# A change to a kernel

A Trainium2 kernel in raw Bass. Each change is traced through the code before it is run; then its result is given, and at the end why.

## The inputs

From the reference program:

~~~python
D_MODEL = 1024
BATCH = 1
SEQ = 256
DEPTH = 1
N_HEADS = 8
HEAD_DIM = 64
ATTN_WIDTH = N_HEADS * HEAD_DIM
ROPE_THETA = 10000.0
MOBA_BLOCK = 256
MOBA_TOPK = 3
Q_CHUNK = 64
SSM_GROUP_SIZE = 16
SSM_GROUPS = 32
SSM_WIDTH = SSM_GROUPS * SSM_GROUP_SIZE
SSM_STATE = 64
DT_MIN = 0.001
DT_MAX = 0.1
IN_WIDTH = SSM_WIDTH + 3 * ATTN_WIDTH + 2 * D_MODEL
N_EXPERTS = 32
TOP_K = 4
D_FF = D_MODEL
SWIGLU_ALPHA = 1.702
SWIGLU_LIMIT = 7.0
MOE_BLOCK = 128
NORM_EPS = 1e-6
NEG_INF = -1e30
DEPTH_2 = 2
N_MIXERS = 2
EPS = 1e-6
NEG_INF_2 = -1e30
MIX_WIDTH = D_MODEL
TOK_WIDTH = 3 * MIX_WIDTH // 4
MEM_WIDTH = MIX_WIDTH // 4
DILATED_GROUPS = ((128, 1), (512, 4), (2048, 16))
ATT_HEAD_DIM = 64
ATT_HEADS = TOK_WIDTH // ATT_HEAD_DIM
HEADS_PER_GROUP = ATT_HEADS // len(DILATED_GROUPS)
BAND_BLOCK = 64
REL_BUCKETS = 32
REL_MAX_DIST = 1024
DN_HEAD_DIM = 128
DN_HEADS = TOK_WIDTH // DN_HEAD_DIM
DN_CONV = 5
DN_CHUNK = 64
MEM_LEN = 256
MEM_HEADS = 4
_drawn_inputs = setup_inputs
def setup_inputs(seed=0):
    out = dict(first_inputs(seed))
    for name, value in second_inputs(seed + 1).items():
        if name != "x":
            out[name + "_2"] = value
    return out
def setup_inputs(seed=0):
    import zlib
    import numpy as np
    out = dict(_drawn_inputs(seed))
    spreads = {}
    factors = {'ssm_lam_re': 64.0,
     'b_gate': 8.0,
     'b_up': 8.0,
     'b_down': 8.0,
     'ssm_b_re': 2.752,
     'ssm_c_re': 5.182,
     'ssm_c_im': 3.054}
    for name, (base, spread) in spreads.items():
        noise = np.random.default_rng([zlib.crc32(name.encode()), seed]).standard_normal(out[name].shape)
        drawn = base * np.exp(spread * noise) if base else spread * noise
        out[name] = jnp.asarray(drawn.astype(out[name].dtype))
    for name, factor in factors.items():
        out[name] = (out[name] * factor).astype(out[name].dtype)
    return out
~~~

## The kernel

This version passes the check below. Parts that the changes do not touch are left out, as marked.

~~~python
from contextlib import ExitStack
import numpy as np
import concourse.bass as bass
from concourse import mybir
P = 128
D = 1024
SEQ = 256
TT = SEQ // P
KD = D // P
EPS = 1e-6
NEG = -1e30
HEADS, HD = 8, 64
# ... lines 13 to 17 left out
E, TOPK, CAP = 32, 4, 64
# ... lines 19 to 21 left out
TW, MW = 768, 256
GROUPS = ((128, 1), (512, 4), (2048, 16))
ATT_HEADS, HPG = 12, 4
BUCKETS, MAX_DIST = 32, 1024
# ... lines 26 to 32 left out
def shape_constants():
# ... lines 34 to 64 left out
    main = np.ascontiguousarray(np.concatenate(cols, 1))
# ... lines 66 to 88 left out
def block_kernel(nc, A, out, names):
# ... lines 90 to 92 left out
    def sem(name):
        return ctx.enter_context(nc.semaphore(name))
# ... lines 95 to 98 left out
    def cols_bc(ap, n):
        return bass.AP(ap.tensor, ap.offset, [list(d) for d in ap.ap] + [[0, n]])
    def rows_bc(ap, n):
        return bass.AP(ap.tensor, ap.offset, [list(ap.ap[0]), [0, n]] + [list(d) for d in ap.ap[1:]])
    class Ordered:
        def __init__(self, eng, own):
            self.eng, self.own, self.n, self.told, self.base = eng, own, 0, {}, None
        def __call__(self, ins, tells=None):
            if tells is None:
                self.n += 1
                ins.then_inc(self.own, 1)
                self.eng.wait_ge(self.own, self.n if self.base is None else self.base + self.n)
# ... lines 111 to 115 left out
    with ctx:
        CON = sb("constants", A["k_main"].shape[1])
        X = sb("x_res", TT * D)
# ... lines 119 to 121 left out
        x3 = X[:, :].rearrange("p (t d) -> p t d", t=TT)
# ... lines 123 to 126 left out
        def bank(b, n=1, rows=P):
            return PS[0:rows, b * 512:(b + n) * 512]
        def ar(at, n, rows=P):
            return AR[0:rows, at:at + n]
        def sm(at, n, rows=P):
            return SM[0:rows, at:at + n]
        ident = con("ident")
        slot_ready = [sem(f"slot_ready{i}") for i in range(SLOTS)]
        pieces = []
        filled = [0] * SLOTS
        def hold(used, count):
            pieces.append((None, used, count))
            return RING[:, (len(pieces) - 1) % SLOTS * SLOT_W:((len(pieces) - 1) % SLOTS + 1) * SLOT_W]
        def piece(src, used, count):
            pieces.append((src, used, count))
            n = len(pieces) - 1
            filled[n % SLOTS] += 1
            shape = [s for s in src.shape][1:]
            w = int(np.prod(shape))
            v = RING[:, (n % SLOTS) * SLOT_W:(n % SLOTS) * SLOT_W + w]
            if len(shape) > 1:
                v = v.rearrange("p (k n) -> p k n", k=shape[0])
            return n, v, filled[n % SLOTS]
        def arrived(pe, pc):
            n, place, loads = pc
            pe.wait_ge(slot_ready[n % SLOTS], 16 * loads)
            return place
        def by_k(w, c0, c1):
            return w[:, c0:c1].rearrange("(k p) n -> p k n", p=P)
        ada_w = A["ada_w"][0]
        w_in = A["w_in"][0]
        (act_order, dve_order) = (sem(n) for n in (
            "act_order", "dve_order"))
# ... lines 160 to 164 left out
        sq_done, ms_done, rt_done = sem("sq_done"), sem("ms_done"), sem("rt_done")
# ... lines 166 to 170 left out
            sem(n) for n in ("bu_ps", "bu_read", "st_ready", "y_ps", "y_ready", "gel_ready"))
# ... lines 172 to 177 stand in the diff
        pc_ada = [piece(by_k(ada_w, n * 512, n * 512 + 512), ada_ps, n + 1) for n in range(6)]
        pc_in = [piece(by_k(w_in, n * 512, n * 512 + 512), proj_ps, n + 1) for n in range(4)]
        pc_ada2 = [piece(by_k(ada_w, n * 512, n * 512 + 512), ada_ps, 6 + 1 + (n - 6) // 4) for n in range(6, 12)]
        pc_gate = [piece(by_k(w_in, (4 + n) * 512, (5 + n) * 512), gate_ps, TT * (n + 1)) for n in range(4)]
        HELD = hold(mod_ps, 2)
        pc_wa = piece(by_k(A["w_attn_branch"][0], 0, D), out_ps, 1)
# ... lines 184 to 189 stand in the diff
        condrep = ar3(3072, 1024, KD)
        gpre, gpost = ar(4096, D), ar(5120, D)
# ... lines 192 to 213 left out
        adaS = HELD[:, 2048:3072]
# ... lines 215 to 220 stand in the diff
        cosR, sinR = sm(320, SEQ), sm(576, SEQ)
# ... lines 222 to 224 left out
        def dma(eng, dst, src, s):
            eng.dma_start(dst, src, allow_slow_non_contiguous=True).then_inc(s, 16)
        def row(ap1):
            return bass.AP(ap1.tensor, ap1.offset, [[0, P]] + [list(d) for d in ap1.ap])
        def stream(sp, first, last):
            for n in range(first, last):
                if n >= SLOTS:
                    sp.wait_ge(pieces[n - SLOTS][1], pieces[n - SLOTS][2])
                src = pieces[n][0]
                if src is None:
                    continue
                shape = list(src.shape)[1:]
                v = RING[:, (n % SLOTS) * SLOT_W:(n % SLOTS) * SLOT_W + int(np.prod(shape))]
# ... lines 238 to 243 stand in the diff
            for g in range(2):
# ... lines 245 to 249 left out
            for n, a in enumerate(("ssm_c_re", "ssm_c_im")):
# ... lines 251 to 256 stand in the diff
            dma(pool, gpre, row(A["mix_pre_g"][0]), mod_in)
            dma(pool, gpost, row(A["mix_post_g"][0]), mod_in)
        def sp_first(sp):
# ... lines 260 to 262 left out
            sp.wait_ge(ssm_in, 16 * 5)
            sp.wait_ge(rope_in, 16)
            stream(sp, 2, FIRST)
        def act_s0(act, o):
# ... lines 267 to 276 left out
            o(act.activation(cosR, cosR, ACT.Sin))
# ... lines 278 to 283 stand in the diff
        def act_tables(act, o, h):
# ... lines 285 to 291 left out
        def quarter_on(dve, o, outp, x, tmp):
# ... lines 293 to 298 stand in the diff
            dve.wait_ge(rope_in, 16)
# ... lines 300 to 382 left out
                m.then_inc(ada_ps, 1)
# ... lines 384 to 389 stand in the diff
                    pe.wait_ge(bc_ev, n - 1)
# ... lines 391 to 395 left out
        def act_rms(act, o, srcs, junk, n):
            for t in range(TT):
                o(act.activation(junk, srcs[t], ACT.Square, accum_out=ssq[:, t:t + 1]), sq_done if t == TT - 1 else None)
            act.wait_ge(ms_done, n)
            o(act.activation(rms, rms, ACT.Sqrt), rt_done)
        def dve_rms(dve, o, n, width=D):
            dve.wait_ge(sq_done, n)
# ... lines 403 to 409 stand in the diff
        D_BASE = 4 * (TURNS.index("delta") + 1)
        def pe_turn(pe, src3, which):
            for t in range(TT):
                pe.wait_ge(nat_ready, TT * TURNS.index(which) + t + 1)
                for b in range(2):
                    for k in range(4):
                        kk = 4 * b + k
                        m = pe.transpose(bank(2 * t + b)[:, k * P:(k + 1) * P], src3[:, t, kk * P:(kk + 1) * P], ident)
                    m.then_inc(turn_ps, 1)
        def act_turned(act, o, dst3, which):
            for t in range(TT):
                for b in range(2):
                    act.wait_ge(turn_ps, turn_base(which) + 2 * t + b + 1)
                    o(act.copy(dst3[:, 4 * b:4 * b + 4, t * P:(t + 1) * P],
                               bank(2 * t + b).rearrange("p (k m) -> p k m", k=4)), turned)
        def pe_after_turn(pe, which):
            pe.wait_ge(turned, turn_base(which) + 4)
# ... lines 427 to 445 left out
        def pe_s2(pe):
# ... lines 447 to 457 left out
            for n in range(2):
                ws = [arrived(pe, pc) for pc in pc_ada2[4 * n:4 * n + 4]]
                for k in range(KD):
                    for j, w in enumerate(ws):
                        m = pe.matmul(bank(n)[32 * j:32 * j + 32, :], cond32[:, k, :], w[:, k, :], start=(k == 0), stop=(k == KD - 1),
                                      tile_position=(0, 32 * j))
                m.then_inc(ada_ps, 1)
        def act_s2(act, o):
# ... lines 466 to 476 left out
            o(act.copy(adaS[:, 0:512], bank(0)), rows_ready)
# ... lines 478 to 483 stand in the diff
                o(dve.tensor_tensor(rtmp, bank(4 + 2 * n, 2).rearrange("p (c s) -> p c s", c=4), rows_bc(sinR, 4), ALU.mult))
# ... lines 485 to 668 left out
        def pe_s5(pe):
# ... lines 670 to 673 left out
            def mod_rows(blocks):
                for n in blocks:
                    j = 32 * (n % 4)
                    one = CON[j:j + 1, names["ones"][0]:names["ones"][0] + P]
# ... lines 678 to 692 stand in the diff
            o(dve.scalar_tensor_tensor(Af, bank(2, 2), 1.0, Af, ALU.add, ALU.add), mod_read)
            o(dve.tensor_tensor(Af, Af, gpre2, ALU.mult))
# ... lines 695 to 708 stand in the diff
        assert SLOTS == 6
        rout_in = sem("rout_in")
        odd_ready = [sem(f"odd_gate_ready{h}") for h in range(2)]
        (mk_ready, pos_ready, wT_ready, bias_in) = (sem(n) for n in (
            "mk_ready", "pos_ready", "wT_ready", "bias_in"))
        ff_ps, x2_ready = sem("ff_ps"), sem("x2_ready")
        class Steps:
            def __init__(self, kind):
                self.p_ready = sem(kind + "_p_ready")
                self.pw_ready = sem(kind + "_pw_ready")
                self.x_ps = sem(kind + "_x_ps")
                self.x_ready = sem(kind + "_x_ready")
                self.pwT_ps = sem(kind + "_pwT_ps")
                self.pwT_ready = sem(kind + "_pwT_ready")
                self.g_ps = sem(kind + "_g_ps")
                self.u_ps = sem(kind + "_u_ps")
                self.gm_ready = sem(kind + "_gm_ready")
                self.sg_ready = sem(kind + "_sg_ready")
                self.a_ready = sem(kind + "_a_ready")
                self.aT_ps = sem(kind + "_aT_ps")
                self.aT_ready = sem(kind + "_aT_ready")
                self.d_ps = sem(kind + "_d_ps")
                self.y_out = sem(kind + "_y_out")
# ... lines 732 to 738 stand in the diff
        rw, rb = ar3(13312, 256, KD), ar(13568, E)
# ... lines 740 to 743 left out
        cnt = ar(14016, E).bitcast(i32)
# ... lines 745 to 751 stand in the diff
        def pool_s6(pool):
# ... lines 753 to 755 left out
            dma(pool, gpre2, row(A["ffn_pre_g"][0]), rout_in)
# ... lines 757 to 766 stand in the diff
            for t in range(TT):
                for k in range(KD):
# ... lines 769 to 774 stand in the diff
            pe.matmul(bank(7)[:, E:2 * E], con("ones"), mk[:, 0, :], start=False, stop=True)
            for t in range(TT):
                m = pe.matmul(bank(7)[:, 2 * E:3 * E], con("ones"), mk[:, t, :], start=(t == 0), stop=(t == 1))
            m.then_inc(router_ps, 1)
            for t in range(TT):
                m = pe.transpose(bank(0, 1, E)[:, t * P:(t + 1) * P], wt[:, t, 0:E], ident)
# ... lines 781 to 787 stand in the diff
                                  start=True, stop=False, skip_group_check=True)
# ... lines 789 to 806 stand in the diff
# ... lines 807 to 812 left out
                o(dve.tensor_scalar(mk[:, t, :], con("experts"), idxf[:, t, 0:1], None, ALU.is_equal))
                for k in range(1, TOPK):
                    o(dve.scalar_tensor_tensor(mk[:, t, :], con("experts"), idxf[:, t, k:k + 1], mk[:, t, :], ALU.is_equal, ALU.add))
# ... lines 816 to 819 left out
            for t in range(TT):
                o(dve.tensor_scalar(wt[:, t, 0:E], con("experts"), idxf[:, t, 0:1], ew[:, t, 0:1], ALU.is_equal, ALU.mult))
                for k in range(1, TOPK):
# ... lines 823 to 829 stand in the diff
# ... lines 830 to 838 left out
        def dve_choose(dve, s, e, r, odd):
# ... lines 840 to 842 left out
            dve.tensor_copy(Ee[odd], ident[0:E, bass.ds(e, 1)].to_broadcast([E, CAP])).then_inc(s.p_ready, 1)
# ... lines 844 to 849 left out
        def dve_glu(dve, s, n):
            dve.wait_ge(s.g_ps, n)
            dve.tensor_scalar(gm, bank(0), LIMIT, None, ALU.min).then_inc(s.gm_ready, 1)
            dve.wait_ge(s.u_ps, n)
# ... lines 854 to 859 left out
        def act_gathered(act, s, n, xT, before=None):
            for b in range(2):
                act.wait_ge(s.x_ps, n * 2 if before is None else before + 1 + b)
                act.copy(xT[:, 4 * b:4 * b + 4, :].rearrange("p k m -> p (k m)"), bank(2 + b)).then_inc(s.x_ready, 1)
        def act_weights(act, s, n, pwT):
            act.wait_ge(s.pwT_ps, n)
            act.copy(pwT, bank(3)[:, 0:SEQ]).then_inc(s.pwT_ready, 1)
# ... lines 867 to 869 left out
        def act_hidden(act, s, n):
            act.wait_ge(s.aT_ps, n)
            act.copy(actT, bank(2)).then_inc(s.aT_ready, 1)
        def act_out(act, s, n):
            act.wait_ge(s.d_ps, n)
            act.copy(Yb, bank(1)).then_inc(s.y_out, 1)
# ... lines 876 to 919 left out
        def pe_main(pe, e, odd, weights):
# ... lines 921 to 924 left out
            pe.wait_ge(main.x_ready, n * 2 + 1)
# ... lines 926 to 935 left out
        def dve_main(dve, e, odd):
            n = e + 1
            dve.wait_ge(main.pwT_ps, n)
            dve_choose(dve, main, e + 1, 0, 1 - odd)
            dve_glu(dve, main, n)
        def pe_further(pe, e, odd, n):
            pe.wait_ge(main.pwT_ready, e + 2)
# ... lines 943 to 955 left out
        def dve_further(dve, e, odd, r, n):
            dve.wait_ge(main.pwT_ps, e + 2)
# ... lines 958 to 969 left out
        def expert_rounds(eng, first_round, extra_round):
            eng.wait_ge(pos_ready, 1)
# ... lines 972 to 978 left out
        def pe_s7(pe):
            def first(i, e, odd):
                def weights(n):
                    for h in range(2):
                        if n == 0:
                            there, before = (odd_ready[h], 0) if odd else (slot_ready[E_SLOT[h]], E_USED[h])
                            pe.wait_ge(there, i * 16 + 16 * (before + 1))
# ... lines 986 to 991 stand in the diff
            pe.wait_ge(main.y_out, E)
# ... lines 993 to 999 left out
        def load_in(sp, name, e, odd=0):
            i = ("w_gate", "w_up", "w_down").index(name)
            w = A[name][0][e:e + 1] if isinstance(e, int) else A[name][0][bass.ds(e, 1)]
            for h in range(2):
                if i < 2:
                    src, dst = w[:, :, h * 512:(h + 1) * 512], (gate_w[odd], up_w)[i][h]
                else:
                    src, dst = w[:, h * 512:(h + 1) * 512, :], down_w[h]
                there = odd_ready[h] if i == 0 and odd else slot_ready[E_SLOT[2 * i + h]]
# ... lines 1009 to 1020 stand in the diff
            def behind(e, i, odd):
                further(sp, e, taken)
                sp.wait_ge(main.u_ps, e + 1)
                sp.wait_ge(extra.s_ps, taken)
                load_in(sp, "w_up", e + 1)
                sp.wait_ge(main.d_ps, e + 1)
# ... lines 1027 to 1033 left out
        def post(dve, o, n, b0, gain, tells, tmp):
            dve_rms(dve, o, n)
            for t in range(TT):
                o(dve.scalar_tensor_tensor(tmp, bank(b0 + 2 * t, 2), rms[:, t:t + 1], gain, ALU.mult, ALU.mult))
# ... lines 1038 to 1071 stand in the diff
                w = A["att_w_out_2"][0]
# ... lines 1073 to 1084 left out
        gA, gB = ar(2048, D), ar(3072, D)
# ... lines 1086 to 1099 stand in the diff
        tmpP = ar(4096, D)
        tmpJ = ar(5120, D)
        PRE = ("attention", "ffn0", "delta", "ffn1")
        def act_pre(act, o, n_rms, k):
            act_rms(act, o, [x3[:, t, :] for t in range(TT)], tmpJ, n_rms)
            act_turned(act, o, hT2, PRE[k])
        def dve_pre(dve, o, n_rms, k, gains):
            dve_rms(dve, o, n_rms)
            dve.wait_ge(gain_in, 16 * gains)
            for t in range(TT):
                o(dve.scalar_tensor_tensor(hn[:, t, :], x3[:, t, :], rms[:, t:t + 1], gA, ALU.mult, ALU.mult), nat_ready)
        def pe_pre(pe, k):
            pe_turn(pe, hn, PRE[k])
            pe_after_turn(pe, PRE[k])
# ... lines 1114 to 1146 stand in the diff
            for t in range(TT):
# ... lines 1148 to 1164 left out
        def pe_ffn(pe, i):
            pe_pre(pe, 2 * i + 1)
            pe.wait_ge(post_done, 2 * (i + 1))
# ... lines 1168 to 1189 left out
        def act_ffn(act, o, i, n_rms):
            act.wait_ge(post_done, 2 * (i + 1))
            act_pre(act, o, n_rms, 2 * i + 1)
            for n in range(11):
                act.wait_ge(gu_ps, 11 * i + n + 1)
                if n >= 2:
                    act.wait_ge(gu_done, 11 * i + n - 1)
                o(act.activation(sil[n % 2], bank(4 + 2 * (n % 2)), ACT.Silu), gu_silu)
            act.wait_ge(dn_ps, 6 * (i + 1))
            act_rms(act, o, [bank(2 * t, 2) for t in range(TT)], tmpJ, n_rms + 1)
        def dve_ffn(dve, o, i, n_rms):
            dve_pre(dve, o, n_rms, 2 * i + 1, 4 * (i + 1))
            for n in range(11):
                dve.wait_ge(gu_silu, 11 * i + n + 1)
                o(dve.tensor_tensor(actF[:, 2 * n:2 * n + 2, :].rearrange("p c s -> p (c s)"), sil[n % 2], bank(5 + 2 * (n % 2)), ALU.mult), gu_done)
            post(dve, o, n_rms + 1, 0, gB, ffn_done, tmpP)
# ... lines 1206 to 1247 stand in the diff
            pe_rows(pe, arrived(pe, pc_at[3]), (2, 3), hT2, KD, proj_ps)
# ... lines 1249 to 1258 left out
            pe.wait_ge(bm_in, 16 * 12)
# ... lines 1260 to 1267 left out
            pe_mem_probs(pe, 0)
# ... lines 1269 to 1275 stand in the diff
                o(act.copy(qkA[:, 4 * n:4 * n + 4, :].rearrange("p c s -> p (c s)"), bank((4, 6, 0)[n], 2)), proj_ev)
# ... lines 1277 to 1290 left out
            act_mem_attention(act, o, 0)
# ... lines 1292 to 1298 stand in the diff
                    n = 4 + 3 * t + g
# ... lines 1300 to 1332 left out
        (onorm_in, on_ready, lev_in, L_ready, t_first, t_ready) = (sem(n) for n in (
# ... lines 1334 to 1352 left out
        LEVELS = 7
        lev_at = names["before"][0]
        levC = CON[:, lev_at:lev_at + LEVELS * 2 * P]
# ... lines 1356 to 1367 left out
        def pool_delta_loads(pool):
            for c in range(CH):
# ... lines 1370 to 1380 stand in the diff
                    masked = 3 * ((LEVELS - 1) * d + n - 1)
# ... lines 1382 to 1387 left out
            dma(pool, onr, row(A["dn_out_norm_2"][0]), onorm_in)
# ... lines 1389 to 1397 stand in the diff
                    pe.matmul(bank(0)[:, t * 24:(t + 1) * 24], hT2[:, k, t * P:(t + 1) * P], w[:, k, 0:24], start=(k == 0), stop=(k == KD - 1))
# ... lines 1399 to 1426 left out
            for b in range(NT):
                if b >= 8:
                    pe.wait_ge(turned, D_BASE + b - 7)
# ... lines 1430 to 1435 left out
            pe.wait_ge(turned, D_BASE + NT)
# ... lines 1437 to 1448 left out
            pe.wait_ge(turned, D_BASE + NT + QT)
# ... lines 1450 to 1462 left out
        def pe_delta(pe, d):
# ... lines 1464 to 1530 left out
            m.then_inc(o_ps, 1)
# ... lines 1532 to 1539 stand in the diff
            def silu(n):
# ... lines 1541 to 1586 left out
            for b in range(3):
                act.wait_ge(turn_ps, D_BASE + NT + QT + b + 1)
                for j in range(4):
# ... lines 1590 to 1596 stand in the diff
            o(act.activation(intra, intra, ACT.Exp), df_exp)
# ... lines 1598 to 1608 left out
            o(act.copy(merge4(wTD), bank(3, 2)[:, 0:DH * P]), uw_ready)
# ... lines 1610 to 1618 stand in the diff
# ... lines 1619 to 1655 left out
            dve.wait_ge(turned, D_BASE + NT + QT)
# ... lines 1657 to 1666 left out
# ... lines 1667 to 1673 stand in the diff
# ... lines 1674 to 1694 left out
            dve.wait_ge(lev_in, 16)
# ... lines 1696 to 1731 left out
        def store_out(sp):
            for t in range(TT):
                sp.wait_ge(ffn_done, 2 + t + 1)
                sp.dma_start(out[0, t * P:(t + 1) * P, :], x3[:, t, :]).then_inc(out_stored, 16)
            sp.wait_ge(out_stored, 16 * TT)
        block = ctx.enter_context(nc.Block())
        @block.sync
# ... lines 1739 to 1752 stand in the diff
# ... lines 1753 to 1755 left out
        def _(act):
# ... lines 1757 to 1761 left out
# ... lines 1762 to 1774 stand in the diff
# ... lines 1775 to 1779 left out
# ... lines 1780 to 1792 stand in the diff
# ... lines 1793 to 1795 left out
# ... lines 1796 to 1802 stand in the diff
# ... lines 1803 to 1805 left out
def kernel(**inputs):
# ... lines 1807 to 1812 left out
    A, fed = {}, {}
    for name, a in arrays.items():
        fed[f"in_{name}"] = a
        A[name] = nc.dram_tensor(f"in_{name}", a.shape, mybir.dt.from_np(a.dtype), kind="ExternalInput").ap()
# ... lines 1817 to 1820 left out
~~~

## The check

Each version is built for the chip and then run in the instruction-level simulator with its race detector on. The run must end, and the outputs must be finite and agree with the reference within bounds. A version can fail by a data race, a semaphore race, a deadlock, NaN or inf, wrong values, a read of memory that it has not written, or a refusal by the build. The simulator fills memory that was never written with NaN and refuses most reads of bytes that still belong to an earlier tile.

## Change 1, to the kernel above

~~~diff
--- before.py
+++ after.py
@@ -172,6 +172,8 @@
         ys_ready = sem("ys_ready")
         (gate_ready, x1_ready) = (sem(n) for n in (
             "gate_ready", "x1_ready"))
+        (hot_in, neg_ready, bv_ready, bv_stored, mem_in, mkv_ps, mem_ready, mkv_ready) = (sem(n) for n in (
+            "hot_in", "neg_ready", "bv_ready", "bv_stored", "mem_in", "mkv_ps", "mem_ready", "mkv_ready"))
         (gate_ps, mod_ps, mod_read, rows_ready, c_in) = (sem(n) for n in ("gate_ps", "mod_ps", "mod_read", "rows_ready", "c_in"))
         (turn_ps, turned, nat_ready, fn_asked, fn_done, proj_ev, out_ps, router_ps) = (sem(n) for n in (
             "turn_ps", "turned", "nat_ready", "fn_asked", "fn_done", "proj_ev", "out_ps", "router_ps"))
@@ -184,6 +186,8 @@
         pc_glu = piece(by_k(A["ssm_w_glu"][0], 0, SW), out_ps, 2)
         pc_ws = piece(by_k(A["w_ssm_branch"][0], 0, D), out_ps, 3)
         pc_out = [piece(by_k(A["w_out"][0], n * 512, n * 512 + 512), out_ps, 3 + n + 1) for n in range(2)]
+        assert hold(mod_ps, 2) is not None
+        pc_mem = [piece(by_k(A["mem_w_kv_2"][i], 0, 2 * MW), mkv_ps, i + 1) for i in range(2)]
         def ar3(at, n, k):
             return ar(at, n).rearrange("p (k m) -> p k m", k=k)
         shm, Am, GTm = ar(0, D), ar(D, D), ar(2 * D, D)
@@ -215,6 +219,16 @@
         gel, sglu, ysT = ar3(10240, 1024, SQ), ar3(11264, 1024, SQ), ar3(12288, 1024, SQ)
         mgd, mtmp = ar3(16384, 2048, TT), ar(18432, 1024)
         mgT = ar3(6144, 2048, KD)
+        hotS, relS = ar(18432, 3 * 2 * SEQ, BUCKETS + 1), ar(19968, ATT_HEADS, BUCKETS + 1)
+        bvS = ar(20480, 2 * SEQ)
+        mem_nat = ar3(20480, 2048, TT)
+        mem_T = [ar3(8192, 2048, KD), ar3(14336, 2048, KD)]
+        kvNow = ar(21504, 1024)
+        kvKept = CON[:, names["before"][0]:names["before"][0] + 1024]
+        def kv_of(x):
+            return x[:, 0:512].rearrange("p (c s) -> p c s", c=2), x[:, 512:1024].rearrange("p (t n) -> p t n", t=TT)
+        kvM = [ar(4096 + 1024 * i, 1024) for i in range(2)]
+        mem_g = sm(1136, 2 * KD).rearrange("p (i k) -> p i k", i=2)
         c_col, cond = sm(0, KD), sm(8, KD)
         (lam_re, lam_im, dt_c, mag, th, frq, tc, lbr, lbi, cr, ci, den, fhi, flo) = (sm(16 + 16 * n, SJ) for n in range(14))
         dcol, ssq, rms = sm(256, SQ), sm(260, TT), sm(262, TT)
@@ -238,6 +252,29 @@
                 if len(shape) > 1:
                     v = v.rearrange("p (k n) -> p k n", k=shape[0])
                 sp.dma_start(v, src).then_inc(slot_ready[n % SLOTS], 16)
+        bv_dram = nc.dram_tensor("band_bias", [ATT_HEADS, 2 * SEQ], f32, kind="Internal").ap()
+        def pool_bias_loads(pool):
+            pool.wait_ge(neg_ready, 1)
+            dma(pool, hotS, A["k_hot"], hot_in)
+            dma(pool, relS[0:BUCKETS, :], A["rel_bias_2"], hot_in)
+        def pool_bias_store(pool):
+            pool.wait_ge(bv_ready, 3)
+            for g in range(3):
+                dma(pool, bv_dram[HPG * g:HPG * (g + 1), :], bvS[32 * g:32 * g + HPG, :], bv_stored)
+            pool.wait_ge(bv_stored, 16 * 3)
+        def dve_bias(dve, o):
+            o(dve.memset(relS, NEG), neg_ready)
+        def pe_bias(pe):
+            pe.wait_ge(hot_in, 32)
+            for g in range(3):
+                m = pe.matmul(bank(7)[32 * g:32 * g + HPG, :], relS[:, HPG * g:HPG * g + HPG], hotS[:, g * 2 * SEQ:(g + 1) * 2 * SEQ],
+                              start=True, stop=True, tile_position=(0, 32 * g))
+            m.then_inc(router_ps, 1)
+            pe.wait_ge(bv_ready, 3)
+        def act_bias(act, o):
+            act.wait_ge(router_ps, 1)
+            for g in range(3):
+                o(act.copy(bvS[32 * g:32 * g + HPG, :], bank(7)[32 * g:32 * g + HPG, :]), bv_ready)
         def pool_s0(pool):
             for s, a in ((lam_re, "ssm_lam_re"), (lam_im, "ssm_lam_im")):
                 dma(pool, s, A[a][0].rearrange("(j g) s -> (g s) j", g=2), par_in)
@@ -251,6 +288,8 @@
                 dma(pool, craw[n], A[a][0].rearrange("(q r) c s -> (r c) q s", q=SQ), ssm_in)
             dma(pool, dcol, A["ssm_d"][0].rearrange("(q p) -> p q", p=P), ssm_in)
             dma(pool, sinR.bitcast(i32), row(A["positions"][0]), rope_in)
+            pool_bias_loads(pool)
+            dma(pool, mem_g, A["mem_norm_2"].rearrange("i (k p) -> p i k", p=P), mem_in)
             dma(pool, x3, A["x"][0].rearrange("(t p) d -> p t d", p=P), x_in)
             for n, d in enumerate((shm, Am, GTm)):
                 dma(pool, d, row(A["ada_b"][0][n * D:(n + 1) * D]), mod_in)
@@ -278,6 +317,7 @@
             o(act.activation(sinR, sinR, ACT.Sin), rope_tab)
             act.wait_ge(x_in, 16)
             act_rms(act, o, [x3[:, t, :] for t in range(TT)], hT[:, 0:4, :].rearrange("p k m -> p (k m)"), 1)
+            act_bias(act, o)
             for n in range(4):
                 act.wait_ge(bc_ps, n + 1)
                 o(act.copy(BC[n], bank(6 + n % 2).rearrange("p (q m) -> p q m", q=SQ)), bc_ev)
@@ -293,6 +333,7 @@
             o(dve.tensor_scalar(tmp, x, 0.25, None, ALU.is_gt))
             return dve.scalar_tensor_tensor(outp, x, 0.25, tmp, ALU.add, ALU.subtract)
         def dve_s0(dve, o):
+            dve_bias(dve, o)
             dve.wait_ge(cond_silu, 1)
             o(dve.tensor_copy(condrep, cols_bc(cond, P)))
             o(dve.tensor_copy(cond32, cols_bc(cond, 32)), cond_ready)
@@ -384,6 +425,7 @@
         def pe_s0(pe):
             pe.wait_ge(cond_ready, 1)
             pe_ada(pe, pc_ada, 0)
+            pe_bias(pe)
             for n in range(4):
                 pe.wait_ge(bc_ready, n + 1)
                 if n >= 2:
@@ -403,7 +445,7 @@
             o(dve.tensor_scalar(rms, ssq, 1.0 / width, EPS, ALU.mult, ALU.add), ms_done)
             dve.wait_ge(rt_done, n)
             o(dve.reciprocal(rms, rms))
-        TURNS = ("mixer", "merged", "experts", "memory0", "attention", "ffn0", "memory1", "delta", "ffn1")
+        TURNS = ("mixer", "merged", "memory", "experts", "attention", "ffn0", "delta", "ffn1")
         NT, QT, OT = 9, 6, 3
         def turn_base(which):
             return 4 * TURNS.index(which) + (NT + QT + OT if which == "ffn1" else 0)
@@ -478,6 +520,7 @@
             o(act.copy(adaS[0:64, 512:1024], bank(1)[0:64, :]), rows_ready)
         def dve_s2(dve, o):
             dve.wait_ge(rope_tab, 1)
+            dve.wait_ge(bv_stored, 16 * 3)
             for n, (raw, dst) in enumerate(((qraw, qT), (kraw, kT))):
                 dve.wait_ge(rot_ps, n + 1)
                 o(dve.tensor_tensor(dst, raw.rearrange("p (c s) -> p c s", c=4), rows_bc(cosR, 4), ALU.mult))
@@ -678,15 +721,35 @@
                     m = pe.matmul(bank(n % 4), one, adaS[j:j + 1, n // 4 * 512:(n // 4 + 1) * 512], start=True, stop=True, tile_position=(j, 0))
                 m.then_inc(mod_ps, 1)
             pe_rows(pe, arrived(pe, pc_out[0]), (4, 6), mgT, KD, out_ps)
+            pe_turn(pe, mem_nat, "memory")
+            pe_after_turn(pe, "memory")
             mod_rows(range(4))
             pe_rows(pe, arrived(pe, pc_out[1]), (5, 7), mgT, KD, out_ps)
             pe.wait_ge(mod_read, 1)
             mod_rows(range(4, 6))
+            pe_kv(pe, 0)
+        def pe_kv(pe, i):
+            w = arrived(pe, pc_mem[i])
+            pe.wait_ge(mem_ready, 2)
+            for c in range(2):
+                for k in range(KD):
+                    pe.matmul(bank(2)[:, c * SEQ:(c + 1) * SEQ], w[:, k, c * P:(c + 1) * P], mem_T[i][:, k, :], start=(k == 0), stop=(k == KD - 1))
+            for t in range(TT):
+                for k in range(KD):
+                    m = pe.matmul(bank(3)[:, t * MW:(t + 1) * MW], mem_T[i][:, k, t * P:(t + 1) * P], w[:, k, MW:2 * MW],
+                                  start=(k == 0), stop=(k == KD - 1))
+            m.then_inc(mkv_ps, 1)
+        def act_kv(act, o, i):
+            act.wait_ge(mkv_ps, i + 1)
+            o(act.copy(kvM[i], bank(2, 2)), mkv_ready)
         def dve_s5(dve, o):
             dve.wait_ge(out_ps, 3)
             for t in range(TT):
                 o(dve.tensor_tensor(mtmp, sgs[:, t, :], bank(4 + 2 * t, 2), ALU.mult))
                 o(dve.tensor_tensor(mgd[:, t, :], mgd[:, t, :], mtmp, ALU.add), nat_ready)
+            dve_rms(dve, o, 2)
+            for t in range(TT):
+                o(dve.tensor_scalar(mem_nat[:, t, :], mem_nat[:, t, :], rms[:, t:t + 1], None, ALU.mult), nat_ready)
             dve.wait_ge(rout_in, 16 * 7)
             dve.wait_ge(mod_ps, 1)
             o(dve.tensor_tensor(Bf, Bf, bank(0, 2), ALU.add))
@@ -695,14 +758,17 @@
             dve.wait_ge(mod_ps, 2)
             o(dve.tensor_tensor(GTf, GTf, bank(0, 2), ALU.add))
             o(dve.tensor_tensor(GTf, GTf, gpost2, ALU.mult))
-            dve_rms(dve, o, 2)
+            dve_rms(dve, o, 3)
             for t in range(TT):
                 o(dve.scalar_tensor_tensor(mtmp, bank(4 + 2 * t, 2), rms[:, t:t + 1], GTm, ALU.mult, ALU.mult))
                 o(dve.tensor_tensor(x3[:, t, :], x3[:, t, :], mtmp, ALU.add), x1_ready)
         def act_s5(act, o):
             act_turned(act, o, mgT, "merged")
+            act.wait_ge(mem_in, 32)
+            act_rms(act, o, [mem_nat[:, t, :] for t in range(TT)], ar(10240, D), 2)
+            act_turned(act, o, mem_T[0], "memory")
             act.wait_ge(out_ps, 5)
-            act_rms(act, o, [bank(4 + 2 * t, 2) for t in range(TT)], ar(10240, D), 2)
+            act_rms(act, o, [bank(4 + 2 * t, 2) for t in range(TT)], ar(10240, D), 3)
         FIRST = len(pieces)
         E_SLOT = [(FIRST + i) % SLOTS for i in range(SLOTS)]
         E_USED = [filled[s] for s in E_SLOT]
@@ -732,7 +798,7 @@
                 self.s_ps = sem(kind + "_s_ps")
         main, extra = Steps("first"), Steps("further")
         Bf, Af, GTf = ar(0, D), ar(D, D), ar(12288, D)
-        gpre2, gpost2 = ar(11264, D), ar(4096, D)
+        gpre2, gpost2 = ar(11264, D), ar(19456, D)
         odd_gate = [ar(0, SLOT_W), ar(8192, SLOT_W)]
         h2 = ar3(6144, 2048, TT)
         h2T = ar3(8192, 2048, KD)
@@ -745,7 +811,7 @@
         wT = ar(14048, SEQ, E)
         bgs, bus, bds = ar(14336, FF, E), ar(15360, FF, E), ar(16384, D, E)
         Psel, Pw = ar3(17408, 256, TT), ar3(17664, 256, TT)
-        PwT, Ee = [ar(17920, SEQ), ar(5648, SEQ)], [ar(18176 + CAP * n, CAP, E) for n in range(2)]
+        PwT, Ee = [ar(17920, SEQ), ar(14048, SEQ)], [ar(18176 + CAP * n, CAP, E) for n in range(2)]
         XT = ar3(18432, 1024, KD)
         XTf, PwTf = ar3(16384, 1024, KD), ar(13312, SEQ)
         gm, um, sg, act_, actT, Yb = (ar(19456 + 512 * n, 512) for n in range(6))
@@ -757,10 +823,19 @@
             dma(pool, gpost2, row(A["ffn_post_g"][0]), rout_in)
             dma(pool, rw, A["router_w"][0].rearrange("(k p) e -> p k e", p=P), rout_in)
             dma(pool, rb, row(A["router_b"][0]), rout_in)
+            pool.wait_ge(nat_ready, 2 * TT)
+            dma(pool, mem_nat, A["mem_2"][0].rearrange("(t p) d -> p t d", p=P), mem_in)
+            pool.wait_ge(turned, turn_base("memory") + 4)
+            for i in (1, 0):
+                pool.tensor_tensor(mem_T[i], mem_T[0], cols_bc(mem_g[:, i, :], SEQ), ALU.mult).then_inc(mem_ready, 1)
             pool.wait_ge(x1_ready, 1)
-            for d, a in ((bgs, "b_gate"), (bus, "b_up"), (bds, "b_down")):
+            dma(pool, bds, A["b_down"][0], bias_in)
+            pool.wait_ge(bias_in, 16)
+            pool.wait_ge(mkv_ps, 2)
+            for d, a in ((bgs, "b_gate"), (bus, "b_up")):
                 dma(pool, d, A[a][0], bias_in)
         def pe_s6(pe):
+            pe.wait_ge(mkv_ready, 1)
             pe_turn(pe, h2, "experts")
             pe_after_turn(pe, "experts")
             pe.wait_ge(rout_in, 16 * 7)
@@ -769,6 +844,7 @@
                     m = pe.matmul(bank(6)[:, t * E:(t + 1) * E], h2T[:, k, t * P:(t + 1) * P], rw[:, k, :],
                                   start=(k == 0), stop=(k == KD - 1))
             m.then_inc(router_ps, 1)
+            pe_kv(pe, 1)
             pe.wait_ge(mk_ready, 1)
             pe.matmul(bank(7)[:, 0:E], con("before"), mk[:, 0, :], start=True, stop=True)
             pe.matmul(bank(7)[:, E:2 * E], con("before"), mk[:, 1, :], start=True, stop=False)
@@ -781,7 +857,7 @@
             m.then_inc(router_ps, 1)
             pe.wait_ge(wT_ready, 1)
             pe.wait_ge(pos_ready, 1)
-            pe.wait_ge(bias_in, 48)
+            pe.wait_ge(bias_in, 16)
             for t in range(TT):
                 for d in range(2):
                     m = pe.matmul(bank(4 + 2 * t + d), wT[:, t * P:(t + 1) * P], bds[:, d * 512:(d + 1) * 512],
@@ -789,18 +865,20 @@
             m.then_inc(extra.s_ps, 1)
         def act_s6(act, o):
             act.wait_ge(x1_ready, 2)
-            act_rms(act, o, [x3[:, t, :] for t in range(TT)], ar(10240, D), 3)
+            act_rms(act, o, [x3[:, t, :] for t in range(TT)], ar(10240, D), 4)
+            act_kv(act, o, 0)
             act_turned(act, o, h2T, "experts")
             act.wait_ge(fn_asked, 1)
             o(act.activation(ew, ew, ACT.Exp), fn_done)
-            act.wait_ge(router_ps, 3)
+            act_kv(act, o, 1)
+            act.wait_ge(router_ps, 4)
             o(act.copy(wT, bank(0, 1, E)[:, 0:SEQ]), wT_ready)
         def dve_s6(dve, o):
-            dve_rms(dve, o, 3)
+            dve_rms(dve, o, 4)
             for t in range(TT):
                 o(dve.scalar_tensor_tensor(h2[:, t, :], x3[:, t, :], rms[:, t:t + 1], Af, ALU.mult, ALU.mult))
                 o(dve.tensor_tensor(h2[:, t, :], h2[:, t, :], Bf, ALU.add), nat_ready)
-            dve.wait_ge(router_ps, 1)
+            dve.wait_ge(router_ps, 2)
             o(dve.tensor_tensor(lg, bank(6)[:, 0:2 * E].rearrange("p (t e) -> p t e", t=TT), rows_bc(rb, TT), ALU.add))
             for t in range(TT):
                 o(dve.max(top8[:, t, :], lg[:, t, :]))
@@ -823,7 +901,7 @@
                     o(dve.tensor_scalar(eqt, con("experts"), idxf[:, t, k:k + 1], ew[:, t, k:k + 1], ALU.is_equal, ALU.mult))
                     last = dve.tensor_tensor(wt[:, t, 0:E], wt[:, t, 0:E], eqt, ALU.add)
                     o(last, mk_ready if (t, k) == (TT - 1, TOPK - 1) else None)
-            dve.wait_ge(router_ps, 2)
+            dve.wait_ge(router_ps, 3)
             o(dve.memset(posm, 0.0))
             o(dve.memset(wt[:, :, E:E + 1], 0.0))
             o(dve.scalar_tensor_tensor(posm[:, :, 0:E], bank(7)[:, 0:2 * E].rearrange("p (t e) -> p t e", t=TT), 1.0, mk, ALU.add, ALU.mult))
@@ -986,6 +1064,7 @@
                         else:
                             pe.wait_ge(slot_ready[E_SLOT[2 * n + h]], e * 16 + 16 * (E_USED[2 * n + h] + 1))
                 pe_main(pe, e, odd, weights)
+            pe.wait_ge(bias_in, 48)
             pe_gather(pe, main, 1)
             pe_weights(pe, main, 1)
             expert_rounds(pe, first, lambda e, odd, r, n: pe_further(pe, e, odd, n))
@@ -1009,12 +1088,13 @@
                 sp.dma_start(dst, src.rearrange("a (k p) n -> p (a k) n", p=P)).then_inc(there, 16)
         def sp_s7(sp):
             for i, name in enumerate(("w_gate", "w_up", "w_down")):
+                if name == "w_down":
+                    sp.wait_ge(router_ps, 2)
+                    load_in(sp, "w_gate", 1, 1)
                 for h in range(2):
                     used = pieces[FIRST - SLOTS + 2 * i + h]
                     sp.wait_ge(used[1], used[2])
                 load_in(sp, name, 0)
-            sp.wait_ge(router_ps, 1)
-            load_in(sp, "w_gate", 1, 1)
             sp.wait_ge(pos_ready, 1)
             taken = sp.alloc_register("further_SP")
             sp.reg_mov(taken, 1)
@@ -1038,34 +1118,30 @@
                 o(dve.tensor_tensor(x3[:, t, :], x3[:, t, :], tmp, ALU.add), tells)
         def act_s8(act, o):
             act.wait_ge(ff_ps, 1)
-            act.wait_ge(bv_stored, 16)
-            act_rms(act, o, [bank(4 + 2 * t, 2) for t in range(TT)], ar(10240, D), 4)
+            o(act.copy(kvNow, kvM[0]), mkv_ready)
+            o(act.copy(kvKept, kvM[1]))
+            act_rms(act, o, [bank(4 + 2 * t, 2) for t in range(TT)], ar(10240, D), 5)
         def dve_s8(dve, o):
-            post(dve, o, 4, 4, GTf, x2_ready, ar(4096, D))
+            post(dve, o, 5, 4, GTf, x2_ready, ar(0, D))
         def pe_s8(pe):
             for t in range(TT):
                 for d in range(2):
                     m = pe.matmul(bank(4 + 2 * t + d), con("zero_rows", E), bgs[:, d * 512:(d + 1) * 512],
                                   start=False, stop=True, skip_group_check=True)
             m.then_inc(ff_ps, 1)
-        (mem_in, mkv_ps, mkv_ready, gain_in) = (sem(n) for n in (
-            "mem_in", "mkv_ps", "mkv_ready", "gain_in"))
+        gain_in = sem("gain_in")
         (post_done, gu_ps, gu_silu, gu_done, dn_ps, ffn_done) = (sem(n) for n in (
             "post_done", "gu_ps", "gu_silu", "gu_done", "dn_ps", "ffn_done"))
-        (hot_in, bv_ready, bv_stored, bm_in) = (sem(n) for n in (
-            "hot_in", "bv_ready", "bv_stored", "bm_in"))
-        out_stored, neg_ready = sem("out_stored"), sem("neg_ready")
-        pc_at_ffn = []
-        pc_mem, pc_ao, pc_gu, pc_dn = [], [], [], []
+        bm_in, out_stored = sem("bm_in"), sem("out_stored")
+        pc_ao, pc_gu, pc_dn = [], [], []
         MOE_PIECES = SLOTS
         LAST = FIRST + MOE_PIECES
         def moe_last():
             for i in range(SLOTS):
-                pieces.append((None, (main.g_ps, main.u_ps, main.d_ps)[i // 2], E))
+                pieces.append((None, (main.g_ps, main.u_ps, main.d_ps)[i // 2], E - 1 if i < 2 else E))
                 filled[E_SLOT[i]] += E // 2 if i < 2 else E
         moe_last()
         def layer_pieces(i):
-            pc_mem.append(piece(by_k(A["mem_w_kv_2"][i], 0, 2 * MW), mkv_ps, i + 1))
             if i == 0:
                 w = A["att_w_in_2"][0]
                 pc_at.extend(piece(by_k(w, n * 512, n * 512 + 512), proj_ps, 4 + n + 1) for n in range(5))
@@ -1086,14 +1162,12 @@
         hn = ar3(6144, 2048, TT)
         yA = ar3(6144, 2048, KD)
         hT2 = ar3(8192, 2048, KD)
-        mem_nat, mem_n, mem_T, mem_g = ar3(15360, 2048, TT), ar3(17408, 2048, TT), ar3(19456, 2048, KD), ar(4096, D)
-        kmT, vm = ar3(21504, 512, 2), ar3(22016, 512, TT)
+        kmT, vm = kv_of(kvNow)
         prob3 = [ar(4096, 1024), ar(5120, 1024), ar(8192, 1024)]
         qkA = ar3(10240, 3072, 12)
         vA = ar3(13312, 1536, TT)
         qmA = ar3(14848, 512, 2)
         BM = [[ar3(15360 + 1024 * (3 * t + g), 1024, HPG) for g in range(3)] for t in range(TT)]
-        hotS, relS, bvS = ar(4096, 3 * 2 * SEQ, BUCKETS + 1), ar(5632, ATT_HEADS, BUCKETS + 1), ar3(4096, 1536, 3)[0:HPG]
         mx3, dn3, em3, mxx = ar3(9216, 12, 3), ar3(9228, 12, 3), ar3(9240, 12, 3), ar(9252, HPG)
         actF = ar3(10240, FC2 * SEQ, FC2)
         sil = [ar(16384, 512), ar(16896, 512)]
@@ -1114,33 +1188,6 @@
         def pool_gains(pool, i, names2):
             for d, a in zip((gA, gB), names2):
                 dma(pool, d, row(A[a][i]), gain_in)
-        def pool_mem(pool, i):
-            dma(pool, mem_nat, A["mem_2"][0].rearrange("(t p) d -> p t d", p=P), mem_in)
-            dma(pool, mem_g, row(A["mem_norm_2"][i]), mem_in)
-        def act_mem(act, o, i, n_rms):
-            act.wait_ge(mem_in, 32 * (i + 1))
-            act_rms(act, o, [mem_nat[:, t, :] for t in range(TT)], tmpJ, n_rms)
-            act_turned(act, o, mem_T, f"memory{i}")
-            act.wait_ge(mkv_ps, i + 1)
-            o(act.copy(kmT.rearrange("p c s -> p (c s)"), bank(4)))
-            o(act.copy(vm.rearrange("p t n -> p (t n)"), bank(5)), mkv_ready)
-        def dve_mem(dve, o, i, n_rms):
-            dve.wait_ge(mem_in, 32 * (i + 1))
-            dve_rms(dve, o, n_rms)
-            for t in range(TT):
-                o(dve.scalar_tensor_tensor(mem_n[:, t, :], mem_nat[:, t, :], rms[:, t:t + 1], mem_g, ALU.mult, ALU.mult), nat_ready)
-        def pe_mem(pe, i):
-            pe_turn(pe, mem_n, f"memory{i}")
-            pe_after_turn(pe, f"memory{i}")
-            w = arrived(pe, pc_mem[i])
-            for c in range(2):
-                for k in range(KD):
-                    pe.matmul(bank(4)[:, c * SEQ:(c + 1) * SEQ], w[:, k, c * P:(c + 1) * P], mem_T[:, k, :], start=(k == 0), stop=(k == KD - 1))
-            for t in range(TT):
-                for k in range(KD):
-                    m = pe.matmul(bank(5)[:, t * MW:(t + 1) * MW], mem_T[:, k, t * P:(t + 1) * P], w[:, k, MW:2 * MW],
-                                  start=(k == 0), stop=(k == KD - 1))
-            m.then_inc(mkv_ps, 1)
         def half_head(x, c0, i):
             return x[HD * (i % 2):HD * (i % 2) + HD, c0 + i // 2, :]
         def pe_mem_scores(pe, i, qm):
@@ -1206,42 +1253,20 @@
         def pool_ffn(pool, i):
             pool.wait_ge(post_done, 2 * (i + 1))
             pool_gains(pool, i, ("norm_ffn_pre_2", "norm_ffn_post_2"))
-        bv_dram = nc.dram_tensor("band_bias", [ATT_HEADS, 2 * SEQ], f32, kind="Internal").ap()
-        def pool_bias(pool):
-            pool.wait_ge(pos_ready, 1)
-            pool.wait_ge(neg_ready, 1)
-            dma(pool, hotS, A["k_hot"], hot_in)
-            dma(pool, relS[0:BUCKETS, :], A["rel_bias_2"], hot_in)
-            pool.wait_ge(bv_ready, 1)
-            dma(pool, bv_dram.rearrange("(g h) r -> h g r", g=3), bvS, bv_stored)
-            pool.wait_ge(bv_stored, 16)
         def pool_s9(pool):
             pool.wait_ge(x2_ready, 2)
             pool_gains(pool, 0, ("norm_mix_pre_2", "norm_mix_post_2"))
-            pool_mem(pool, 0)
-            pool.wait_ge(mkv_ready, 1)
+            pool.wait_ge(ff_ps, 1)
             for t in range(TT):
                 for g in range(3):
                     for a in range(2):
                         src = bass.AP(bv_dram.tensor, bv_dram.offset + (HPG * g + a) * 2 * SEQ + SEQ - (t + 1) * P,
                                       [[1, P], [2 * 2 * SEQ, 2], [1, SEQ]])
                         dma(pool, BM[t][g][:, 2 * a:2 * a + 2, :], src, bm_in)
-        def dve_bias(dve, o):
-            o(dve.memset(relS, NEG), neg_ready)
-        def pe_bias(pe):
-            pe.wait_ge(hot_in, 32)
-            for g in range(3):
-                m = pe.matmul(bank(g, 1, HPG), relS[:, HPG * g:HPG * g + HPG], hotS[:, g * 2 * SEQ:(g + 1) * 2 * SEQ], start=True, stop=True)
-            m.then_inc(router_ps, 1)
-            pe.wait_ge(bv_ready, 1)
-        def act_bias(act, o):
-            act.wait_ge(router_ps, 4)
-            o(act.copy(bvS.rearrange("h g r -> h (g r)"), bank(0, 3, HPG)), bv_ready)
         def pe_s9(pe):
             pe.wait_ge(x2_ready, 2)
-            pe_mem(pe, 0)
             pe_pre(pe, 0)
-            pe.wait_ge(mkv_ready, 1)
+            pe.wait_ge(mkv_ready, 3)
             pe_cols(pe, arrived(pe, pc_at[0]), 4, hT2, KD, proj_ps)
             pe_cols(pe, arrived(pe, pc_at[1]), 6, hT2, KD, proj_ps)
             pe_cols(pe, arrived(pe, pc_at[2]), 0, hT2, KD, proj_ps)
@@ -1269,7 +1294,6 @@
             pe.wait_ge(pv_ev, 12)
             pe_out(pe, 0)
         def act_s9(act, o):
-            act_mem(act, o, 0, 5)
             act_pre(act, o, 6, 0)
             for n in range(3):
                 act.wait_ge(proj_ps, 4 + n + 1)
@@ -1292,7 +1316,6 @@
             act.wait_ge(out_ps, 7)
             act_rms(act, o, [bank(4 + 2 * t, 2) for t in range(TT)], tmpJ, 7)
         def dve_s9(dve, o):
-            dve_mem(dve, o, 0, 5)
             dve_pre(dve, o, 6, 0, 2)
             for t in range(TT):
                 for g in range(3):
@@ -1370,11 +1393,11 @@
                 dma(pool, taps[:, c, :], A["dn_conv_2"][0][:, c * P:(c + 1) * P].rearrange("k p -> p k"), dl_in)
             dma(pool, alog, row(A["dn_a_log_2"][0].rearrange("d h -> (d h)")), dl_in)
             dma(pool, dtb, row(A["dn_dt_bias_2"][0].rearrange("d h -> (d h)")), dl_in)
-            dma(pool, levC, A["k_levels"], lev_in)
         def pool_s11(pool):
             pool.wait_ge(ffn_done, 2)
             pool_gains(pool, 1, ("norm_mix_pre_2", "norm_mix_post_2"))
-            pool_mem(pool, 1)
+            pool.wait_ge(mkv_ready, 4)
+            dma(pool, levC, A["k_levels"], lev_in)
             for d in range(2):
                 pool.wait_ge(L_ready, d + 1)
                 for n in range(1, LEVELS):
@@ -1389,9 +1412,8 @@
         DL_IN = 16 * (CH + 2)
         def pe_s11(pe):
             pe.wait_ge(ffn_done, 2)
-            pe_mem(pe, 1)
             pe_pre(pe, 2)
-            pe.wait_ge(mkv_ready, 2)
+            pe.wait_ge(mkv_ready, 4)
             w = arrived(pe, pc_dw[0])
             for t in range(TT):
                 for k in range(KD):
@@ -1532,8 +1554,8 @@
             pe.wait_ge(o_read, d + 1)
         def act_s11(act, o):
             act.wait_ge(ffn_done, 2)
-            act_mem(act, o, 1, 10)
-            act_pre(act, o, 11, 2)
+            o(act.copy(kvNow, kvKept), mkv_ready)
+            act_pre(act, o, 10, 2)
             def raw(n):
                 act.wait_ge(proj_ps, 10 + n + 1)
                 o(act.copy(rawP[:, 4 * n:4 * n + 4, 2:2 + SEQ], bank((4, 0, 2, 4)[n], 2).rearrange("p (c s) -> p c s", c=4)), proj_ev)
@@ -1590,7 +1612,7 @@
                     t, h = (4 * b + j) // DH, (4 * b + j) % DH
                     o(act.copy(yA[:, h, t * P:(t + 1) * P], bank(b)[:, j * P:(j + 1) * P]), turned if j == 3 else None)
             act.wait_ge(out_ps, 9)
-            act_rms(act, o, [bank(4 + 2 * t, 2) for t in range(TT)], tmpJ, 12)
+            act_rms(act, o, [bank(4 + 2 * t, 2) for t in range(TT)], tmpJ, 11)
         def act_delta(act, o, d):
             second = 1 - d
             act.wait_ge(df_ready, 2 * d + 1)
@@ -1610,9 +1632,8 @@
             act.wait_ge(st_ps, d + 1)
             o(act.copy(merge4(stD), bank(5, 2)[:, 0:DH * P]), s_out)
         def dve_s11(dve, o):
-            dve_mem(dve, o, 1, 10)
             dve.wait_ge(dl_in, DL_IN)
-            dve_pre(dve, o, 11, 2, 6)
+            dve_pre(dve, o, 10, 2, 6)
             o(dve.memset(spread(rawP[:, 0, 0:1], [PADW, CH], [1, TAPS // 2]), 0.0))
             o(dve.memset(spread(rawP[:, 0, SEQ + TAPS // 2:SEQ + TAPS // 2 + 1], [PADW, CH], [1, TAPS // 2]), 0.0))
             for t in range(TT):
@@ -1667,7 +1688,7 @@
             o(dve.tensor_tensor(oN, oN, rows_bc(onr, NM), ALU.mult))
             dve.wait_ge(fn_done, 8)
             o(dve.tensor_tensor(merge4(oN), merge4(oN), merge4(zN), ALU.mult), on_ready)
-            post(dve, o, 12, 4, gB, post_done, tmpP)
+            post(dve, o, 11, 4, gB, post_done, tmpP)
         def dve_delta(dve, o, d):
             first, second = (0, 1) if d == 0 else (1, 0)
             def per(x):
@@ -1739,14 +1760,15 @@
         def _(sp):
             sp_first(sp)
             sp_s7(sp)
+            stream(sp, LAST, LAST + 2)
             sp.wait_ge(ff_ps, 1)
-            stream(sp, LAST, len(pieces))
+            stream(sp, LAST + 2, len(pieces))
             store_out(sp)
         @block.gpsimd
         def _(pool):
             pool_s0(pool)
+            pool_bias_store(pool)
             pool_s6(pool)
-            pool_bias(pool)
             pool_s9(pool)
             pool_ffn(pool, 0)
             pool_delta_loads(pool)
@@ -1762,13 +1784,12 @@
             act_s3(act, o)
             act_s5(act, o)
             act_s6(act, o)
-            act_bias(act, o)
             act_s7(act)
             act_s8(act, o)
             act_s9(act, o)
             act_ffn(act, o, 0, 8)
             act_s11(act, o)
-            act_ffn(act, o, 1, 13)
+            act_ffn(act, o, 1, 12)
         @block.vector
         def _(dve):
             o = Ordered(dve, dve_order)
@@ -1780,13 +1801,12 @@
             dve_s3(dve, o)
             dve_s5(dve, o)
             dve_s6(dve, o)
-            dve_bias(dve, o)
             dve_s7(dve)
             dve_s8(dve, o)
             dve_s9(dve, o)
             dve_ffn(dve, o, 0, 8)
             dve_s11(dve, o)
-            dve_ffn(dve, o, 1, 13)
+            dve_ffn(dve, o, 1, 12)
         @block.tensor
         def _(pe):
             pe_s0(pe)
@@ -1796,7 +1816,6 @@
             pe_s3(pe)
             pe_s5(pe)
             pe_s6(pe)
-            pe_bias(pe)
             pe_s7(pe)
             pe_s8(pe)
             pe_s9(pe)
~~~

### Trace

1. Hunks in order.
- Semaphores `hot_in` … `mkv_ready` move up; `mem_ready` is new.
- Pieces: a second hold, then two `pc_mem` pieces, before FIRST.
- New AR views: `hotS` 18432, `relS` 19968, `bvS` 20480, `mem_nat` 20480-22528, `mem_T` 8192 and 14336, `kvM` 4096-6144, `kvNow` 21504, `kvKept` in CON, `mem_g` in SM.
- Bias code moves to s0, on bank 7, with three stores and a `bv_stored` wait in `dve_s2`.
- TURNS is reordered.
- s5 gains memory norm, turn and `pe_kv(0)`; rms numbers shift.
- `gpost2` moves to 19456, `PwT[1]` to 14048.
- s6: Pool loads memory and scales it; `bias_in` is split; `pe_kv(1)`; `router_ps` waits rise by one.
- s7: odd gate load moves, `bias_in` 48 wait. s8: kv copies, tmp at 0. `moe_last` uses E - 1.
- s9/s11: memory blocks removed; `levC` load moves; rms 10-12. SP streams two pieces before `ff_ps`.

2. Bias in s0. `memset(relS, NEG)` covers 33 rows and tells `neg_ready`; Pool waits for it, then loads rows 0-31, so row 32 keeps NEG. PE waits `hot_in` 32, the full count of both DMAs. The outputs are `bank(7)[32 * g:32 * g + HPG]`, columns tile 32g, matching `tile_position=(0, 32 * g)`. Each start clears bits only in its own quadrant, as the Trainium skill states under PSUM. Act waits `router_ps` 1 and copies at partitions 0, 32, 64; PE waits `bv_ready` 3 before the BC work, which reuses bank 7.

3. Can s0 lock? Act reaches `act_bias` after rms 1, which needs DVE's `ms_done` 1. Act already stood there before evacuating any BC bank. PE adds a wait on Act and the wait for `hot_in` 32. The unprinted part of `dve_s0` decides whether DVE needs a BC product first; no printed line shows such a need. Pool finishes all its s0 loads, x included, before `pool_bias_store`, so `x_in` arrives.

4. `bvS` 20480-20992 is read by three DMAs. Pool and DVE wait `bv_stored` 48, the full total. `hotS` and `relS` are done once PE passes `bv_ready` 3. Pool's later `gpost2` load at 19456 comes after that in Pool order. The tenants of 18432-20992 during s0/s1 stand in omitted lines.

5. Ring. Pieces: ada 0-5, in 6-9, ada2 10-15, gate 16-19, HELD 20 (slot 2), wa 21, glu 22, ws 23, out 24-25, hold 26 (slot 2), mem 27-28 (slots 3, 4), FIRST = 29. In `stream`, 26 still waits `mod_ps` 2 before its `continue`. Does this block piece 27 in a cycle? `mod_ps` 2 comes from `mod_rows(range(4, 6))`, ahead of `pe_kv(0)`, and out pieces 24 and 25 were already issued. No cycle. Each mem piece is 8 × 512 = 4096, a full slot.

6. Expert slots become 5,0,1,2,3,4. `sp_s7` waits on pieces 23,24 for gate; 25,26 for up; 27,28 for down, that is `mkv_ps` 1 and 2. The odd gate load now precedes the down load and waits `router_ps` 2, the logits, when `h2T` has been read. `odd_gate[1]` 8192-12288 also covers `mem_T[0]`, which `pe_kv(0)` read earlier on PE. `mem_T[1]` is outside it, so loading before `pe_kv(1)` is harmless.

7. s5. Pool waits `nat_ready` 4 (mixer 2, merged 2), so both products of `sgs` are done, then loads `mem_nat`. Act waits `mem_in` 32: gain 16 plus memory 16, the full total. Its junk at 10240 overlays `gel`, last read by the DVE product that tells `ys_ready`, which PE awaits before the branch that tells `out_ps` 3, and merged needs `out_ps` 3. `dve_rms` 2, then in-place scaling with `nat_ready` 5 and 6; `pe_turn` for index 2 waits 2*2+1 = 5 and 6. PE waits `turned` through `pe_after_turn`: 8 + 4 = 12. Then `mod_rows` reuses banks 0-3.

8. Pool waits `turned` 12 and runs `for i in (1, 0)`: first `mem_T[1]` = `mem_T[0]` × gain 1, then `mem_T[0]` in place × gain 0. Is the second write ordered behind the first read with no wait? Both touch the same partitions. The Trainium skill (GPSIMD reference) says core k starts N+1 when it has finished its share of N; the danger there is only partitions of a different core. The second does not read the first's output. PE waits `mem_ready` 2. Operands are all SBUF, shape [128, 8, 256]. Gain view `p i k` agrees with k·128+p. Closed for the hardware.

9. Banks for `pe_kv(0)`: 2 and 3. `mod_read`, told by the Af instruction reading `bank(2, 2)`, is awaited before the last `mod_rows`, which uses only 0 and 1. The groups within bank 2 run one after the other, so their clears hurt no partial sum. Act copies to `kvM[0]` and tells `mkv_ready` 1; `pe_s6` waits it before its turn. `pe_kv(1)` follows the experts' turn, which PE has seen evacuated. Gather in s7 reuses banks 2-3 after PE's `wT_ready` wait, and Act tells that after `act_kv(1)`.

10. s6 progress: Act order is rms 4, kv 0, turned, Exp, kv 1, wT. Exp precedes kv 1, and PE does kv 1 before waiting `mk_ready`, so no cycle. `router_ps` totals: bias 1, logits 2, counts 3, transposes 4; waits 2, 3, 4 agree. Pool loads `bds` and waits 16, so 16 on PE can only mean `bds`. `bgs` and `bus` wait `mkv_ps` 2, freeing 14336-16384; PE waits 48 before the s7 gather.

11. `kvM` 4096-6144 through s7: old tenants `gpost2` and `PwT[1]` have moved. `gpost2` 19456-20480 clears `mtmp` (ends 19456) and `mem_nat` (starts 20480), and is read by DVE before `gm` is written there. `PwT[1]` 14048-14304 overlays `wT`; PE reads `wT` before it issues the `pwT_ps` that lets Act write. TensorE matmuls complete in program order by the skill. `cnt` ends at 14048. Closed.

12. s8. After `ff_ps` Act copies `kvM[0]` to `kvNow`, over `actT` and `Yb`, both consumed by PE; then `kvM[1]` to `kvKept`. `kvKept` is 1024 columns of the 1792 that `levC` overwrites later. Does s9 or ffn0 read a constant inside those? The layout is omitted, so this stays open; printed s9 lines name none. DVE tmp at 0 overlays the odd gate, done by `ff_ps`. BM spans 15360-21504, ends where `kvNow` begins, and Pool waits `x2_ready` 2 and `ff_ps`.

13. s9/s11 counts. `mkv_ready`: 1, 2, then 3 in s8, 4 in s11; waits 1, 3, 4 agree. `levC` loads after 4, so after `kvKept` has been read. `kvNow` is rewritten after `ffn_done` 2, past the attention. rms: s5 2,3; s6 4; s8 5; s9 6,7; ffn0 8,9; s11 10,11; ffn1 12,13, equal on both engines. D_BASE = 4*(6+1) = 28, and `turn_base("ffn1")` = 28+18.

14. Early stream: LAST = 35, slots 5 and 0, the even gates. The last even expert is 30, so `main.g_ps` 31 = E - 1. Could a further round of expert 30 still read that gate? `behind` waits `extra.s_ps` at `taken` before loading the next `w_up`, so SP has passed expert 30's rounds. Expert 31 uses `odd_gate`. Fill counts E // 2 match.

15. Nothing printed fails. The riskiest new access is Pool's in-place scaling of `mem_T[0]` behind its read, closed by core-local order and `mem_ready` 2; next is `kvKept` in CON, bounded by `mkv_ready` 4. The remaining doubt lies in omitted tenants and in whether the race detector shares step 8's view. The forecast is a pass.

Verdict before the run: it passes the check (chance of passing: 70 in 100).

### Result

The version failed with a data race.

~~~text
RaceCondition: Single-core race (core 0)
WRITE(x_res) without proper synchronization with prior op READ(x_res) which is Activation instruction #291, but this WRITE is only synchronized with Activation instructions through #290.
Prior Instruction I-1000 : ACT Activation wait:S[rt_done]>=5 out=[dt.float32@arena_set+5120:[[22600, 128], [1, 1024]], dt.float32@smalls_set+260:[[1280, 128], [1, 1]]] in=[dt.float32@x_res_set:[[2048, 128], [1, 1024]], 0, 1, 0] func=ActivationFunctionType.Square  update:S[act_order]++1
Current Instruction I-2549 : DVE TensorTensor wait:S[dve_order]>=231 out=[dt.float32@x_res_set:[[2048, 128], [1, 1024]]] in=[dt.float32@x_res_set:[[2048, 128], [1, 1024]], dt.float32@arena_set:[[22600, 128], [1, 1024]]] op=AluOpType.add  update:S[x2_ready]++1
~~~

## Trying a fix

The message names Activation instruction #291, I-1000: a Square that reads `x_res` with its junk at arena offset 5120, after `rt_done` 5. That is `tmpJ`, so it is the first Square of `act_pre(act, o, 6, 0)` in `act_s9`. The writer, I-2549, is the DVE add in `post` that tells `x2_ready`. DVE waits only for `rt_done` 5, which is the Sqrt that ends `act_s8`, hence #290. Act can therefore square x before its update. Removing `act_mem(act, o, 0, 5)` set this off: its `mem_in` wait had followed Pool's `x2_ready` 2. A repair must make Act wait for both row updates; before `act_pre` in `act_s9` is the place. The printed siblings `act_s11` and `act_ffn` still wait for `ffn_done` or `post_done`.

~~~diff
--- before.py
+++ after.py
@@ -1295,4 +1295,5 @@
             pe_out(pe, 0)
         def act_s9(act, o):
+            act.wait_ge(x2_ready, 2)
             act_pre(act, o, 6, 0)
             for n in range(3):
~~~

Act now reads `x3` only after both DVE additions, which also gives the attention norm the updated x. No cycle arises: DVE reaches `x2_ready` 2 through `sq_done` 5 and `rt_done` 5, both told by `act_s8` beforehand, and no semaphore count changes. The remaining risk is a later fault hidden by this one, mainly a constant under `kvKept` that a left-out line of attention or ffn0 reads. The printed counts of s9 and s11 agree, so a pass is likelier. Chance of passing: 83 in 100.

The patched version passed the check.

The check passes with Act waiting for both updates of `x3`, which bears out the cause; the patched version was not run on a chip. The patch cures the fault and keeps the whole change. It gives up overlap of the first Square with the second row tile's update. The end of `act_s8` would serve as well. "DVE waits only for `rt_done` 5" is too narrow: `dve_rms` also has `dve.wait_ge(sq_done, n)`.

## Why change 1 failed

A wait for a count that compute instructions tell orders the waiting engine behind those instructions and the earlier compute of their engine, and behind nothing later: `rt_done` 5 is told by Act's own Sqrt, and waiting for it told Act nothing of DVE's later additions. Before the change the order was indirect: `act_mem` waited for Pool's memory loads, issued behind `pool.wait_ge(x2_ready, 2)`, and for an `ms_done` that DVE told after its additions. A chip would be harmed too (not run): Act could sum squares of the old `x3`, giving a wrong norm.

The trace in hindsight. The counts in step 13 hold, but the trace stopped at them. It matched totals ("rms: s5 2,3; s6 4; s8 5; s9 6,7") and did not ask what orders the first Square of `act_s9` behind DVE's additions. The numbers tie the statistics to the right turn; they do not order the read of `x3` behind its update. Step 1 wrote only "memory blocks removed" and listed none of the waits inside them, and step 12 followed Act through s8 without looking at its next instruction.

The printed code showed it. `pe_s9` and `pool_s9` keep `wait_ge(x2_ready, 2)`, and `act_s11` keeps `act.wait_ge(ffn_done, 2)` ahead of its `act_pre`; `act_s9` had no such line left. Step 15's "Nothing printed fails" is therefore false, and the riskiest access was not among those it named. The patched version needed one wait and no change of a count.

To carry over. When a removed block contained waits of an engine, even indirect ones through a DMA issued after another engine's signal, take the instructions left on that engine after it and find, for each, a wait or a chain of waits that covers the last writer of what it reads and the last users of what it writes.
